# A change to a kernel

A Trainium2 kernel in Tile. Each change is traced through the code before it is run; then its result is given, and at the end why.

## The inputs

From the reference program:

~~~python
D_MODEL = 1024
BATCH = 1
SEQ = 1024
DEPTH = 1
GRID_W = 64
CTX_LEN = 256
NA_HEADS = 8
NA_DH = 64
NA_W = NA_HEADS * NA_DH
NA_KH = 8
NA_KW = 16
GDN_HEADS = 4
GDN_DK = 128
GDN_DV = 128
GDN_W = GDN_HEADS * GDN_DV
GDN_QKV_W = 2 * GDN_HEADS * GDN_DK + GDN_W
GDN_CHUNK = 64
CONV_K = 5
ROPE_AXIS_DIM = GDN_DK // 2
ROPE_BASE = 10000.0
EPS = 1e-6
MIX_W = NA_W + GDN_W
IN_WIDTHS = (NA_W, NA_W, NA_W, NA_W, GDN_QKV_W, GDN_W, 2 * GDN_HEADS, 2 * GDN_HEADS)
IN_DIM = sum(IN_WIDTHS)
IN_SPLITS = tuple(int(s) for s in np.cumsum(IN_WIDTHS)[:-1])
kernel_name = 'hybrid_natten_gdn_diffusion_block'
_drawn_inputs = setup_inputs
def setup_inputs(seed: int = 0) -> dict:
    key = jax.random.key(seed)
    ks = jax.random.split(key, 16)
    f32 = jnp.float32
    nrm = lambda kk, shape, s: jax.random.normal(kk, shape, f32) * s
    x = nrm(ks[0], (BATCH, SEQ, D_MODEL), 1.0)
    c = nrm(ks[1], (BATCH, D_MODEL), 1.0)
    ctx = nrm(ks[2], (BATCH, CTX_LEN, D_MODEL), 1.0)
    c_ctx = nrm(ks[3], (D_MODEL,), 1.0)
    w_ada = nrm(ks[4], (DEPTH, D_MODEL, 3 * D_MODEL), 0.5 * D_MODEL ** -0.5)
    b_ada = nrm(ks[5], (DEPTH, 3 * D_MODEL), 0.01)
    g_pre = 1.0 + nrm(ks[6], (DEPTH, D_MODEL), 0.02)
    g_post = 1.0 + nrm(ks[7], (DEPTH, D_MODEL), 0.02)
    w_in = nrm(ks[8], (DEPTH, D_MODEL, IN_DIM), D_MODEL ** -0.5)
    conv_w = nrm(ks[9], (DEPTH, CONV_K, GDN_QKV_W), CONV_K ** -0.5)
    rpb = nrm(ks[10], (DEPTH, NA_HEADS, 2 * NA_KH - 1, 2 * NA_KW - 1), 0.1)
    A_log = jnp.log(jax.random.uniform(ks[11], (DEPTH, 2, GDN_HEADS), f32, 1.0, 16.0))
    dt = jnp.exp(jax.random.uniform(ks[12], (DEPTH, 2, GDN_HEADS), f32,
                                    math.log(1e-3), math.log(1e-1)))
    dt_bias = dt + jnp.log(-jnp.expm1(-dt))
    gdn_norm_w = 1.0 + nrm(ks[13], (DEPTH, GDN_DV), 0.02)
    w_out = nrm(ks[14], (DEPTH, MIX_W, D_MODEL), MIX_W ** -0.5)
    return {'x': x, 'c': c, 'ctx': ctx, 'c_ctx': c_ctx, 'w_ada': w_ada, 'b_ada': b_ada,
            'g_pre': g_pre, 'g_post': g_post, 'w_in': w_in, 'conv_w': conv_w, 'rpb': rpb,
            'A_log': A_log, 'dt_bias': dt_bias, 'gdn_norm_w': gdn_norm_w, 'w_out': w_out}
def setup_inputs(seed=0):
    import zlib
    import numpy as np
    out = dict(_drawn_inputs(seed))
    spreads = {}
    factors = {'b_ada': 4.821, 'g_pre': 6.551, 'g_post': 8.0, 'rpb': 8.0, 'gdn_norm_w': 8.0}
    for name, (base, spread) in spreads.items():
        noise = np.random.default_rng([zlib.crc32(name.encode()), seed]).standard_normal(out[name].shape)
        drawn = base * np.exp(spread * noise) if base else spread * noise
        out[name] = jnp.asarray(drawn.astype(out[name].dtype))
    for name, factor in factors.items():
        out[name] = (out[name] * factor).astype(out[name].dtype)
    return out
~~~

## The kernel

This version passes the check below. Parts that the changes do not touch are left out, as marked.

~~~python
import math
from contextlib import ExitStack
import ml_dtypes
import numpy as np
import concourse.bass as bass
import concourse.tile as tile
from concourse import mybir
from concourse._compat import with_exitstack
F32 = mybir.dt.float32
F32R = mybir.dt.float32r
I32 = mybir.dt.int32
AF = mybir.ActivationFunctionType
ALU = mybir.AluOpType
AX = mybir.AxisListType
PSUM = bass.MemoryType.PSUM
DRAM = bass.MemoryType.DRAM
P = 128
D = 1024
S = 1024
CT = 256
KC = 8
EPS = 1e-6
NEG = -1.0e30
NCOLS = (24, 32, 32, 24)
KCOL0 = (0, 8, 24, 40)
GCOL0 = (8, 0, 0, 0)
CTYPE = (0, 1, 1, 2)
GW = 497
RPB_FRONT = 136
RPB_LEN = 136 + 3720 + 136
SKEW = RPB_LEN + 240
# ... lines 32 to 39 left out
    for rt in range(2):
# ... lines 41 to 44 left out
        for ct in (0, 1, 3):
# ... lines 46 to 70 left out
MOFF = {}
# ... lines 72 to 76 left out
MTOT = _o
def layout_inputs(inp):
# ... lines 79 to 96 left out
    return {k: np.ascontiguousarray(v) for k, v in arrays.items()}
def bc(ap, shape):
    return ap.to_broadcast(shape)
W_ORDER = [3, 0, 1, 2, 4, 5, 6, 7]
M_TAGS = {3: ("k", "v"), 7: ("kt", "kt")}
class K:
    def __init__(self, tc, I, out, dbg=None):
        self.tc, self.nc, self.I, self.out = tc, tc.nc, I, out
        self.dbg = dbg or {}
        self.na_first = None
        self.gate = None
    def load(self, dst, src, gate=None):
        r = self.nc.sync.dma_start(dst, src)
        self.last_load = r.ins.name
        gate = gate or self.gate
        if gate:
            self.tc.add_manual_dep(r.ins, gate, mybir.DependencyInfo(mybir.DependencyClass.NoSync,
                                   mybir.DependencyReason.DATA), reason="order of loads")
    def dump(self, name, ap):
        if name in self.dbg:
            self.nc.sync.dma_start(self.dbg[name], ap)
    def rsqrt(self, pool, x, n, tag):
        nc = self.nc
        y = pool.tile([P, n], F32, name=f"rq_y_{tag}", tag=f"rq_y{n}")
        t = pool.tile([P, n], F32, name=f"rq_t_{tag}", tag=f"rq_t{n}")
        nc.vector.tensor_scalar(t.bitcast(I32), x.bitcast(I32), 1, None, ALU.logical_shift_right)
        nc.vector.tensor_scalar(y.bitcast(I32), t.bitcast(I32), -1.0, float(0x5F3759DF), ALU.mult, ALU.add)
        for _ in range(3):
            nc.vector.tensor_tensor(t, y, y, ALU.mult)
            nc.vector.scalar_tensor_tensor(t, t, -0.5, x, ALU.mult, ALU.mult)
            nc.vector.scalar_tensor_tensor(y, t, 1.5, y, ALU.add, ALU.mult)
        return y
    def setup(self, ctx):
        tc, nc, I = self.tc, self.nc, self.I
        self.cp = ctx.enter_context(tc.tile_pool(name="cp", bufs=1, side="left"))
        self.dp = ctx.enter_context(tc.tile_pool(name="dp", bufs=1, space=DRAM))
        cp = self.cp
        c128 = cp.tile([P, 3 * P + 2], F32, name="c128")
# ... lines 135 to 139 left out
        self.cols = cp.tile([P, 117], F32, name="cols")
        self.gg_dram = self.dp.tile([1, D], F32, name="gg_dram")
        self.nwh = cp.tile([P, 1], F32, name="nwh")
        self.ones = cp.tile([P, 1], F32, name="ones")
        nc.gpsimd.memset(self.ones, 1.0)
    def phase0(self):
        tc, nc, I = self.tc, self.nc, self.I
        cp = self.cp
        self.hh = self.hp.tile([P, KC, S], F32R, name="hh")
        self.hl = self.hp.tile([P, KC, S], F32R, name="hl")
        self.chh = self.hp.tile([P, KC, CT], F32R, name="chh")
        self.chl = self.hp.tile([P, KC, CT], F32R, name="chl")
        np_, vp, ps = self.np, self.vp, self.ps
        self.v_dram = self.dp.tile([4, 64, 4, 512], F32, name="v_dram")
        self.gates = np_.tile([P, 10, 16], F32, name="gates")
        self.vcx = np_.tile([P, 2, 512], F32, name="vcx")
        with tc.tile_pool(name="p0", bufs=1, side="right", reuse_waits="tile") as p0:
            vt = p0.tile([P, P], F32, name="vt")
            nc.sync.dma_start(vt[:117], I["vecs"])
            pv = ps.tile([P, 512], F32, name="pv", tag="ta", bufs=3)
# ... lines 160 to 163 left out
            th = p0.tile([P, 16], F32, name="th")
            sc = self.sc = self.np.tile([P, 8, 32], F32, name="sc")
# ... lines 166 to 170 left out
            ss = p0.tile([P, 10], F32, name="ss")
            raw = p0.tile([P, KC, 512], F32, name="raw")
            xt = {}
            def load_x(t):
                x = p0.tile([P, D], F32, name=f"x{t}", tag="x", bufs=5)
                src = I["cx"][t * P:(t + 1) * P, :] if t < 2 else I["x"][(t - 2) * P:(t - 1) * P, :]
                self.load(x, src)
                sq = p0.tile([P, D], F32, name=f"sq{t}", tag="sq", bufs=1)
                nc.scalar.activation(sq, x, AF.Square, accum_out=ss[:, t:t + 1])
                xt[t] = x
            def norm_group(ts):
                n = len(ts)
                for t in ts:
                    if t not in xt:
                        load_x(t)
                var = p0.tile([P, 4], F32, name=f"var{ts[0]}", tag="var", bufs=2)
                nc.vector.tensor_scalar(var[:, :n], ss[:, ts[0]:ts[0] + n], 1.0 / D, EPS, ALU.mult, ALU.add)
                if n < 4:
                    nc.vector.memset(var[:, n:4], 1.0)
                r = self.rsqrt(p0, var, 4, f"x{ts[0]}")
                for i, t in enumerate(ts):
                    nc.vector.tensor_scalar(xt[t], xt[t], r[:, i:i + 1], None, ALU.mult)
            def turn(ts, k):
                pt = ps.tile([P, 512], F32, name=f"pt{ts[0]}_{k}", tag=("ta", "tb")[k % 2], bufs=3 - k % 2)
                for i, t in enumerate(ts):
                    nc.tensor.transpose(pt[:, i * P:(i + 1) * P], xt[t][:, k * P:(k + 1) * P], self.ident)
                return pt
            def modulate(src, hi, lo, k, w):
                m = hi.shape[-1]
                rw = raw[:, k, :m]
                nc.vector.tensor_scalar(rw, src, am[:, k, w:w + 1], ab[k // 4][:, 0, k % 4, w:w + 1],
                                        ALU.mult, ALU.add)
                nc.scalar.copy(hi, rw)
                eng = nc.gpsimd if k % 2 else nc.vector
                eng.tensor_tensor(lo, rw, hi.bitcast(F32), ALU.subtract)
# ... lines 206 to 209 left out
            am = p0.tile([P, 8, 2], F32, name="am")
            ab = []
            for hf in range(2):
                par = [ps.tile([P, 512], F32, name=f"par{hf}{n}", tag="pj", bufs=3) for n in range(2)]
                for k2 in range(4):
                    wt = p0.tile([P, 2, 2, 512], F32, name=f"wada{hf}{k2}", tag="wada", bufs=3)
# ... lines 216 to 226 left out
                rows = p0.tile([P, 2, 512], F32, name=f"rows{hf}", tag="rows", bufs=1)
                nc.vector.tensor_copy(rows[:, 0, :], par[0])
                nc.scalar.copy(rows[:, 1, :], par[1])
                pa = ps.tile([P, 512], F32, name=f"pa{hf}", tag="pj", bufs=3)[:, :16].rearrange(
# ... lines 231 to 234 left out
                abh = p0.tile([P, 2, 4, 2], F32, name=f"ab{hf}")
# ... lines 236 to 260 left out
        self.g_dram = self.dp.tile([P, SKEW], F32, name="g_dram")
        gd = self.g_dram[:, :]
# ... lines 263 to 266 left out
    def res_gate(self, cv, ps, q):
        nc, I = self.nc, self.I
        n = 256 * q
        st = lambda nm: self.wp.tile([P, 512], F32, name=nm, tag="st", bufs=4)
        acc = cv.tile([P, 256], F32, name=f"gacc{q}", tag="gacc", bufs=1)
# ... lines 272 to 286 left out
        pg = ps.tile([P, 512], F32, name=f"pg{q}", tag="ta", bufs=3)
# ... lines 288 to 291 left out
    def load_w(self, pool, c0, n, tag, bufs=(3, 4, 4), halves=2, load=None):
# ... lines 293 to 295 left out
        for kh in range(halves):
            wt = lambda c, dt, nb: pool.tile([P, 528], dt, name=f"w{c}_{tag}_{kh}", tag=f"w{c}", bufs=nb)[
# ... lines 298 to 311 left out
    def mm_chan(self, ps, w, hh, hl, t0, n, perm=False):
        nc = self.nc
        his, los = w
        for k in range(KC):
            wh, wl = his[k], los[k]
            xh, xl = hh[:, k, t0:t0 + n], hl[:, k, t0:t0 + n]
            if perm:
                xh, xl = (v.rearrange("p (a t c) -> p t a c", a=8, t=4) for v in (xh, xl))
            nc.tensor.matmul(ps, wh, xh, start=(k == 0), stop=False)
            nc.tensor.matmul(ps, wh, xl, start=False, stop=False)
            nc.tensor.matmul(ps, wl, xh, start=False, stop=(k == KC - 1))
    def mm_tok(self, ps, w, c0, n, xsel):
        nc = self.nc
        his, los = w
        for k in range(KC):
            wh, wl = his[k][:, c0:c0 + n], los[k][:, c0:c0 + n]
            xh, xl = xsel(k)
            nc.tensor.matmul(ps, xh, wh, start=(k == 0), stop=False)
            nc.tensor.matmul(ps, xl, wh, start=False, stop=False)
            nc.tensor.matmul(ps, xh, wl, start=False, stop=(k == KC - 1))
    def nat_tok(self, t):
        return lambda k: (self.hh[:, k, t * P:(t + 1) * P], self.hl[:, k, t * P:(t + 1) * P])
    def ctx_tok(self, t):
        return lambda k: (self.chh[:, k, t * P:(t + 1) * P], self.chl[:, k, t * P:(t + 1) * P])
    def values(self, pool, w, n, tiles):
        nc = self.nc
        m = 264 if n == 0 else 248
        for t in tiles:
            sel = self.nat_tok(t - 2) if t >= 2 else self.ctx_tok(t)
            pv = self.ps.tile([P, 512], F32, name=f"pv{t}_{n}", tag="pj", bufs=3)
            self.mm_tok(pv[:, :264], w, 0, 264, sel)
            if t >= 2:
                vt = self.wp.tile([P, 512], F32, name=f"vt{t}_{n}", tag="st", bufs=4)
                nc.scalar.copy(vt[:, :m], pv[:, :m])
                r = (t - 2) % 2 * 2
                nc.sync.dma_start(self.v_dram[(t - 2) // 2, :, r:r + 2, 264 * n:264 * n + m].rearrange("c r d -> r c d"),
                                  vt[:, :m])
            else:
                nc.scalar.copy(self.vcx[:, t, 264 * n:264 * n + m], pv[:, :m])
            if n:
                nc.vector.tensor_copy(self.gates[:, t, :], pv[:, 248:264])
    def na_proj(self, ap, ps):
        nc = self.nc
        def emit(nm, src, scale, c0):
            n = src.shape[-1]
            hi = self.wp.tile([P, 512], F32R, name=f"sh_{nm}", tag="st", bufs=4)[:, :n]
            lo = self.wp.tile([P, 512], F32R, name=f"sl_{nm}", tag="st", bufs=4)[:, :n]
            nc.scalar.activation(hi, src, AF.Copy, scale=scale)
            nc.vector.scalar_tensor_tensor(lo, src, scale, hi.bitcast(F32), ALU.mult, ALU.subtract)
            nc.sync.dma_start(self.qkh_dram[rows, c0:c0 + n], hi.bitcast(F32))
            nc.sync.dma_start(self.qkl_dram[rows, c0:c0 + n], lo.bitcast(F32))
        for p in range(4):
            rows = slice(P * p, P * p + P)
            w = self.load_w(self.wp, P * p, P, f"nq{p}")
            for gr in range(2):
                pq = ps.tile([P, 512], F32, name=f"pq{p}_{gr}", tag="pj", bufs=3)
# ... lines 368 to 372 left out
            for gr in (2, 0, 1):
                n = 512 if gr < 2 else 256
                pk = ps.tile([P, 512], F32, name=f"pk{p}_{gr}", tag="pj", bufs=3)
# ... lines 376 to 382 left out
    def gate_proj(self, ap, ps, j, c0):
        nc = self.nc
        w = self.load_w(self.wp, c0, P, f"gz{j}")
        for gr in range(2):
            pz = ps.tile([P, 512], F32, name=f"pz{j}_{gr}", tag="pj", bufs=3)
            self.mm_chan(pz, w, self.hh, self.hl, 512 * gr, 512)
            z = self.wp.tile([P, 512], F32, name=f"st_z{j}{gr}", tag="st", bufs=4)
            nc.scalar.activation(z, pz, AF.Tanh, scale=0.5)
            nc.vector.scalar_tensor_tensor(z, z, 1.0, pz, ALU.add, ALU.mult)
            nc.sync.dma_start(self.z_dram[P * j:P * j + P, 512 * gr:512 * gr + 512], z)
            yield
    def na_load(self, na, p):
        nc = self.nc
        if p % 2 == 0:
            na = self.pf
        qhd, qld = self.qkh_dram[:, :], self.qkl_dram[:, :]
        kl = na.tile([P, S + CT], F32, name=f"kl{p}", tag="kl")
        self.load(kl, qld[P * p:P * p + P, S:])
        qk = []
        for hh in range(2):
            r0 = P * p + 64 * hh
            H, L = (slice(0, 64), slice(64, 128)) if hh == 0 else (slice(64, 128), slice(0, 64))
            qs = na.tile([P, S], F32, name=f"qs{p}_{hh}", tag=f"qs{hh}")
            kh = na.tile([P, S + CT], F32, name=f"kh{p}_{hh}", tag=f"kh{hh}")
            self.load(qs[H], qhd[r0:r0 + 64, :S])
            self.load(qs[L], qld[r0:r0 + 64, :S])
            self.load(kh, bass.AP(qhd.tensor, qhd.offset + r0 * (2 * S + CT) + S,
                                          [[0, 2], [2 * S + CT, 64], [1, S + CT]]))
            qk.append(tuple(tuple(v.bitcast(F32R) for v in pr) for pr in ((qs, kh), (qs[H], kl[H]))))
        return qk
    def na_attn(self, na, ps):
        nc = self.nc
        gd = self.g_dram[:, :]
        vd = self.v_dram.rearrange("n c r d -> (c r) n d")
        def load(p):
            qk = self.na_qk.pop(p) if p in self.na_qk else self.na_load(na, p)
            gts = []
            for hh in range(2):
                gt = na.tile([P, GW], F32, name=f"gt{p}_{hh}", tag="gt", bufs=3)
                base = RPB_FRONT + (2 * p + hh) * 465 + 3 * 31 + 7
                self.load(gt, bass.AP(gd.tensor, gd.offset + base, [[SKEW, P], [1, GW]]))
                gts.append(gt)
            vv = na.tile([P, 4, 4, P], F32, name=f"vv{p}", tag="vv", bufs=2)
            for ct in range(4):
                c0, n = 4 * KCOL0[ct], 4 * NCOLS[ct]
                self.load(vv[:n, ct], vd[c0:c0 + n, :, P * p:P * p + P])
            self.na_first = self.na_first or self.last_load
            zs = na.tile([P, S], F32, name=f"zs{p}", tag="zs", bufs=1)
            self.load(zs, self.z_dram[P * p:P * p + P, :])
            self.na_last = self.last_load
            return qk, gts, vv, zs
        nxt = load(0)
        for p in range(4):
            qk, gts, vv, zs = nxt
            for rt in range(2):
                sums = na.tile([P, 4, 2, 2], F32, name=f"sums{p}_{rt}", tag="sums", bufs=2)
                po = ps.tile([P, 4, P], F32, name=f"po{p}_{rt}", tag="po", bufs=1)
                for ct in range(4):
                    self.na_unit(na, ps, p, rt, ct, qk, vv, gts, self.mk, sums, po)
                    if p < 3 and (rt, ct) == (0, 1):
                        self.gate = self.scan_loads if p == 0 else None
                        nxt = load(p + 1)
                        self.gate = None
                    yield
                zv = zs[:, 512 * rt:512 * rt + 512].rearrange("p (a t c) -> p a t c", a=8, t=4)
                nc.vector.tensor_tensor(zv, po.rearrange("p t (a c) -> p a t c", a=8), zv, ALU.mult)
                rs = na.tile([P, 8], F32, name=f"rs{p}_{rt}", tag="rs", bufs=2)
                nc.vector.tensor_tensor(rs.rearrange("p (a b) -> p a b", a=4), sums[:, :, :, 0], sums[:, :, :, 1],
                                        ALU.add)
                nc.vector.tensor_scalar(rs, rs, 2.0, None, ALU.mult)
                nc.vector.reciprocal(rs, rs)
                rb = na.tile([P, 8, 64], F32, name=f"rb{p}_{rt}", tag="rb", bufs=1)
                nc.gpsimd.tensor_copy(rb, bc(rs.unsqueeze(2), [P, 8, 64]))
                pt = ps.tile([P, 512], F32, name=f"prt{p}_{rt}", tag="sl", bufs=2)
                for ct in range(4):
                    nc.tensor.transpose(pt[:, ct * P:(ct + 1) * P],
                                        rb[:, 2 * ct:2 * ct + 2, :].rearrange("p a b -> p (a b)"), self.ident)
                nc.vector.tensor_tensor(zv, pt.rearrange("p (t a c) -> p a t c", t=4, a=8), zv, ALU.mult)
            if p < 3:
                self.load(self.m_dram[P * p:P * p + P, :], zs)
            else:
                self.split_m(3, zs)
            if p == 2:
                self.w_out_early(self.pf, [("kl", 10), ("qs0", 8), ("qs1", 8), ("kh0", 10), ("kh1", 10)])
                self.w_out_early(self.g3, [("o", 8)])
    def w_out_early(self, pool, tags):
        for tag, n in tags:
            w = pool.tile([P, n, P], F32, name=f"wo_{tag}{len(self.wos)}", tag=tag, bufs=1 if pool is self.pf else 2).rearrange(
                "p t c -> p (t c)")
            for o in range(0, n * P - D + 1, D):
                self.wos.append(w[:, o:o + D])
                if len(self.wos) % 2 == 0:
                    self.split_w(W_ORDER[len(self.wos) // 2 - 1], *self.wos[-2:])
    def split_w(self, k, hi, lo):
        nc = self.nc
        hr, lr = hi.bitcast(F32R), lo.bitcast(F32R)
        for o in range(0, D, 512):
            raw = self.g3.tile([P, 512], F32, name=f"wor{k}_{o}", tag="wor", bufs=2)
            self.load(raw, self.I["w_out"][k * P:(k + 1) * P, o:o + 512], self.na_last)
            nc.scalar.copy(hr[:, o:o + 512], raw)
            nc.gpsimd.tensor_tensor(lr[:, o:o + 512], raw, hi[:, o:o + 512], ALU.subtract)
        self.wo[k] = (hr, lr)
    def split_m(self, k, z):
        nc = self.nc
        hi, lo = (self.g3.tile([P, 10, P], F32, name=f"m{c}{k}", tag=tag, bufs=2).rearrange("p t c -> p (t c)")[
            :, :D] for c, tag in zip("hl", M_TAGS[k]))
        nc.scalar.copy(hi.bitcast(F32R), z)
        nc.vector.tensor_tensor(lo.bitcast(F32R), z, hi, ALU.subtract)
        self.ms[k] = (hi.bitcast(F32R), lo.bitcast(F32R))
    def na_unit(self, na, ps, p, rt, ct, qk, vv, gts, mk, sums, po):
# ... lines 493 to 498 left out
        for hh in range(2):
# ... lines 500 to 502 left out
            gm = na.tile([P, 384], F32, name=f"gm{p}_{u}_{hh}", tag="gm", bufs=2)
            nc.gpsimd.tensor_tensor(gm[:, :n].rearrange("p (n c r) -> p n c r", c=nco, r=4), gv,
                                    mk[:, mo:mo + n].rearrange("p (n c r) -> p n c r", c=nco, r=4), ALU.add)
            pcb = ps.tile([P, 512], F32, name=f"pc{p}_{u}_{hh}", tag="sc", bufs=2)
            pl = ps.tile([P, 512], F32, name=f"pl{p}_{u}_{hh}", tag="sl", bufs=2)
# ... lines 508 to 515 left out
            mi = na.tile([P, 1], F32, name=f"mi{p}_{u}_{hh}", tag="mi", bufs=4)
            nm = na.tile([P, 1], F32, name=f"nm{p}_{u}_{hh}", tag="nm", bufs=4)
            pt = na.tile([P, 640], F32, name=f"pt{p}_{u}_{hh}", tag="pt", bufs=3)
# ... lines 519 to 524 left out
            tl = na.tile([P, 384], F32, name=f"tl{p}_{u}_{hh}", tag="tl", bufs=4)
# ... lines 526 to 529 left out
            tcx = na.tile([P, 2, P], F32, name=f"tcx{p}_{u}_{hh}", tag="tcx", bufs=4)
# ... lines 531 to 542 left out
    def phase2(self):
        tc, nc, I = self.tc, self.nc, self.I
        ps = self.ps
        with tc.tile_pool(name="cv", bufs=1, side="right", reuse_waits="tile") as cv:
            rope = cv.tile([P, 2, 8, 64], F32, name="rope")
            nc.sync.dma_start(rope, I["rope"])
            done = None
            for h in range(4):
# ... lines 551 to 559 left out
                for t0 in (0, 2, 6):
                    n = 2 if t0 == 0 else 4
                    pt = ps.tile([P, 4, P], F32, name=f"vtp{h}_{t0}", tag="tb", bufs=2)
# ... lines 563 to 565 left out
                    vs = cv.tile([P, 4, P], F32, name=f"vs{h}_{t0}", tag="tok", bufs=3)
# ... lines 567 to 573 left out
    def conv(self, cv, ps, chunk, tag, has_ctx):
        nc = self.nc
        w = self.load_w(self.wp, 2048 + P * chunk, P, f"g{tag}")
        xp = cv.tile([P, 1286], F32, name=f"xp_{tag}", tag="xp", bufs=2)
        acc = cv.tile([P, 1282], F32, name=f"acc_{tag}", tag="acc", bufs=5)
# ... lines 579 to 583 left out
        if has_ctx:
            pc = ps.tile([P, 512], F32, name=f"gpc_{tag}", tag="pj", bufs=3)
            self.mm_chan(pc[:, :CT], w, self.chh, self.chl, 0, CT)
            nc.scalar.copy(xp[:, 2:258], pc[:, :CT])
        for gr in range(2):
            pl = ps.tile([P, 512], F32, name=f"gpl_{tag}{gr}", tag="pj", bufs=3)
# ... lines 590 to 600 left out
    def col(t):
        return t * P if t < 2 else t * P + 2
    def qk_tok(self, cv, ps, h, qa, ka, rope):
        nc, col = self.nc, self.col
        kq = cv.tile([P, 18, P], F32, name=f"kq{h}", tag="kq", bufs=2)
        for which, acc in ((1, qa), (0, ka)):
            groups = ((2, 4), (6, 4)) if which else ((0, 2), (2, 4), (6, 4))
            first, m = groups[0][0], 10 - 2 * which
            ss = cv.tile([P, m], F32, name=f"ss{h}{which}", tag=f"ss{which}", bufs=2)
            pts = []
            for t0, n in groups:
                pt = ps.tile([P, 4, P], F32, name=f"tp{h}_{which}_{t0}", tag="ta", bufs=3)
                for t in range(t0, t0 + n):
                    nc.tensor.transpose(pt[:, t - t0, :], acc[:, col(t):col(t) + P], self.ident)
                for t in range(n):
                    sq = cv.tile([P, P], F32, name=f"sq{h}_{which}{t0 + t}", tag="sq", bufs=1)
# ... lines 617 to 623 left out
            for (t0, n), pt in zip(groups, pts):
                tok = cv.tile([P, 4, P], F32, name=f"tok{h}_{which}_{t0}", tag="tok", bufs=3)
                nc.vector.tensor_tensor(tok[:, :n, :], pt[:, :n, :],
                                        bc(r[:, t0 - first:t0 - first + n].unsqueeze(2), [P, n, P]), ALU.mult)
                if t0:
                    rot = cv.tile([P, 4, P], F32, name=f"rot{h}_{which}{t0}", tag="sr", bufs=2)
# ... lines 630 to 638 left out
                pb = ps.tile([P, 4, P], F32, name=f"tb{h}_{which}_{t0}", tag="tb", bufs=2)
# ... lines 640 to 647 left out
    def gate_prep(self, vp, ps):
        tc, nc, I = self.tc, self.nc, self.I
        gt = self.gates
        T = lambda nm, pool=vp: pool.tile([P, 4, 2, 10], F32, name=nm)
        cp = self.cp
        gv = lambda lo: gt[:, :, lo:lo + 8].rearrange("p t (d h) -> p h d t", d=2)
        sm = vp.tile([P, 2, 4, 2], F32, name="sm")
# ... lines 655 to 679 left out
        ea = vp.tile([P, 4, 2], F32, name="ea")
        nc.scalar.activation(ea, sm[:, 0], AF.Exp)
        nc.vector.scalar_tensor_tensor(v8(g), v8(y), -1.0, b8(ea), ALU.mult, ALU.mult)
        pg = ps.tile([P, 512], F32, name="pgc", tag="ta", bufs=3)
# ... lines 684 to 696 left out
        pgt = ps.tile([P, 512], F32, name="pgt", tag="ta", bufs=3)
        nc.tensor.transpose(pgt[:80, :P], fl(gc), self.ident)
        gct = vp.tile([80, P], F32, name="gct")
        nc.vector.tensor_copy(gct, pgt[:80, :P])
        self.gc_dram = self.dp.tile([80, P], F32, name="gc_dram")
        nc.sync.dma_start(self.gc_dram, gct)
    def delta_front(self, g3, ps, h, kq):
        nc = self.nc
        gcd = self.gc_dram[:, :]
        for t0 in range(0, 10, 2):
            em = g3.tile([P, 2, 2, P], F32, name=f"em{h}_{t0}", tag="em", bufs=2)
            nc.sync.dma_start(em, bass.AP(gcd.tensor, gcd.offset + (20 * h + t0) * P, [[0, P], [10 * P, 2], [1, 2 * P]]))
            if t0:
                eq = g3.tile([P, 2, 2, P], F32, name=f"eq{h}_{t0}", tag="eq", bufs=2)
# ... lines 711 to 718 left out
            pk = ps.tile([P, 2, 2, P], F32, name=f"pk{h}_{t0}", tag="ta", bufs=3)
# ... lines 720 to 725 left out
            pm = g3.tile([P, 2, 2, P], F32, name=f"pm{h}_{t0}", tag="pm", bufs=2)
            qe = g3.tile([P, 2, 2, P], F32, name=f"qe{h}_{t0}", tag="qe", bufs=2) if t0 else None
# ... lines 728 to 738 left out
    def inv_load(self, g3, h):
        nc = self.nc
        ab = g3.tile([80, 32, 32], F32, name=f"ab{h}", tag="ab", bufs=2)
        pd = self.pm_dram[h][:, :, :, :]
        for d in range(2):
            for b in range(4):
                r0 = 40 * d + 10 * b
                nc.sync.dma_start(ab[r0:r0 + 10], bass.AP(pd.tensor, pd.offset + 32 * b * 20 * P + d * 10 * P + 32 * b,
                                                          [[P, 10], [20 * P, 32], [1, 32]]))
        return ab
    def inv_blocks(self, g3, hs, abs_):
        nc = self.nc
        vbs, tbs = [], []
        engs = (nc.vector, nc.vector)
        for h in hs:
            vb = g3.tile([80, 32, 32], F32, name=f"vb{h}", tag="vb", bufs=2)
            nc.gpsimd.memset(vb, 0.0)
            vf = vb.rearrange("p a b -> p (a b)")
            nc.gpsimd.memset(bass.AP(vb.tensor, vf.offset, [list(vf.ap[0]), [33, 32]]), 1.0)
            vbs.append(vb)
            tbs.append(g3.tile([80, 256], F32, name=f"tb{h}", tag="tb", bufs=2))
        for m in range(31, 0, -1):
            n = 32 - m
            t3s = [tb[:, :m * n].rearrange("p (a b) -> p a b", a=m) for tb in tbs]
            for eng, ab, vb, t3 in zip(engs, abs_, vbs, t3s):
                eng.tensor_tensor(t3, bc(ab[:, 0:m, m:m + 1], [80, m, n]), bc(vb[:, m:m + 1, m:], [80, m, n]),
                                        ALU.mult)
            for eng, vb, t3 in zip(engs, vbs, t3s):
                eng.tensor_tensor(vb[:, 0:m, m:], vb[:, 0:m, m:], t3, ALU.subtract)
            if m % 3 == 0:
                yield
        yield
        yds = []
        for h, vb in zip(hs, vbs):
            yd = self.dp.tile([80, 32, 32], F32, name=f"yd{h}")
            nc.sync.dma_start(yd, vb)
            yds.append(yd)
        return yds
    def inv_merge(self, g3, ps, h, yd):
        nc = self.nc
        pm = g3.tile([P, 2, 10, P], F32, name=f"pmf{h}", tag="pm", bufs=1)
        nc.sync.dma_start(pm, self.pm_dram[h])
        vd = g3.tile([P, 2, 10, 32], F32, name=f"vd{h}", tag="vd", bufs=1)
        ld = g3.tile([P, 2, 10, 32], F32, name=f"ld{h}", tag="ld", bufs=1)
        for d in range(2):
            for b in range(4):
                r0 = 40 * d + 10 * b
                nc.sync.dma_start(vd[32 * b:32 * b + 32, d, :, :], yd[r0:r0 + 10].rearrange("t j i -> j t i"))
        tm = g3.tile([P, 2, 10, P], F32, name=f"tm{h}", tag="tm", bufs=1)
        xo = g3.tile([P, 10, 64], F32, name=f"xo{h}", tag="xo", bufs=1)
# ... lines 789 to 792 left out
        for b in range(4):
            sl = slice(32 * b, 32 * b + 32)
            nc.scalar.copy(tm[sl, 0, :, sl], vd[sl, 0])
            nc.scalar.copy(tm[sl, 1, :, sl], ld[sl, 1])
            cs = slice(32 * (b % 2), 32 * (b % 2) + 32)
            nc.scalar.copy(xo[sl, :, cs], ld[sl, 0] if b < 2 else vd[sl, 1])
        zt = g3.tile([P, 2, 10, 32], F32, name=f"zt{h}", tag="zt", bufs=1)
        for d in range(2):
            pz = ps.tile([P, 10, 32], F32, name=f"tz{h}_{d}", tag="ta", bufs=3)
# ... lines 802 to 810 left out
        for d in range(2):
            for b in (0, 2):
# ... lines 813 to 815 left out
                if up:
                    pu = ps.tile([P, 10, 32], F32, name=f"tu{h}_{d}{b}", tag="tb", bufs=2)
# ... lines 818 to 822 left out
                if lo:
                    pl = ps.tile([P, 10, 32], F32, name=f"tl{h}_{d}{b}", tag="tb", bufs=2)
# ... lines 825 to 830 left out
        z2 = g3.tile([P, 2, 10, 64], F32, name=f"z2{h}", tag="z2", bufs=1)
        A, B = slice(0, 64), slice(64, 128)
        parts = [(d, t0, 5) for t0 in (0, 5) for d in range(2)]
        for d, t0, n in parts:
            pz = ps.tile([P, 8, 64], F32, name=f"tz2{h}_{d}{t0}", tag="ta", bufs=3)
# ... lines 836 to 840 left out
        for d, t0, n in parts:
            pu = ps.tile([P, 8, 64], F32, name=f"tu2{h}_{d}{t0}", tag="tb", bufs=2)
# ... lines 843 to 855 left out
    def delta_scan(self, g3, ps, h):
        nc = self.nc
        tl = lambda nm, n, b: g3.tile([P, n, P], F32, name=f"{nm}{h}", tag=nm, bufs=b)
        k, v, kt_, tm, qe, eq = tl("k", 10, 2), tl("v", 10, 2), tl("kt", 10, 2), tl("tm", 20, 2), tl("qe", 16, 1), tl("eq", 16, 1)
        if h == 0:
            for c in "hl":
                self.wos.append(g3.tile([P, D], F32, name=f"w{c}7"))
# ... lines 863 to 872 left out
        if h == 3:
            self.w_out_early(g3, [("tm", 20)])
        tm, qe, eq = (w.rearrange("p (d t) c -> p d t c", d=2) for w in (tm, qe, eq))
        o = g3.tile([P, 8, P], F32, name=f"o{h}", tag="o", bufs=2)
        order = [list(range(10)), [1, 0] + list(range(9, 1, -1))]
        seen = set()
        st = [None, None]
        chain = [ps.tile([P, 512], F32, name=f"pa{h}_{d}", tag=f"pa{d}", bufs=1)[:, :P] for d in range(2)]
        for i in range(10):
            for d in range(2):
# ... lines 883 to 885 left out
                if i < 9:
                    kd = g3.tile([P, P], F32, name=f"kd{nm}", tag="kdt", bufs=3)
                    nc.scalar.activation(kd, kt_[:, t, :], AF.Copy, scale=self.kd[:, h, d, t:t + 1])
                if d == 1:
                    vb = g3.tile([P, P], F32, name=f"vb{nm}", tag="vbt", bufs=2)
# ... lines 891 to 893 left out
                if i:
                    y = g3.tile([P, P], F32, name=f"y{nm}", tag="yt", bufs=3)
# ... lines 896 to 899 left out
                vn = g3.tile([P, P], F32, name=f"vn{nm}", tag="vnt", bufs=4)
# ... lines 901 to 905 left out
                if i < 9:
                    nc.tensor.matmul(pa, kd, vn, start=True, stop=True)
                    sn = g3.tile([P, P], F32, name=f"s{nm}", tag=f"st{d}", bufs=3)
# ... lines 909 to 913 left out
                if t >= 2:
                    po = ps.tile([P, 4, P], F32, name=f"po{nm}", tag="os", bufs=1)
# ... lines 916 to 927 left out
        zg = g3.tile([P, S], F32, name=f"zg{h}", tag="zg", bufs=1)
        nc.sync.dma_start(zg, self.z_dram[512 + P * h:512 + P * h + P, :])
        sq = g3.tile([P, P], F32, name=f"osq{h}", tag="osq", bufs=1)
        var = g3.tile([P, 8], F32, name=f"ovar{h}", tag="ovar", bufs=2)
# ... lines 932 to 936 left out
        for gr in range(2):
            pt = ps.tile([P, 4, P], F32, name=f"ot{h}_{gr}", tag="os", bufs=1)
# ... lines 939 to 947 left out
    def phase4(self, p4, ps, last):
        nc, I = self.nc, self.I
        g3 = self.g3
        tl = lambda c, k: p4.tile([P, D], F32, name=f"{c}{k}")
        gt = lambda tag, n: g3.tile([P, n, P], F32, name=f"fin{tag}", tag=tag, bufs=2).rearrange("p t c -> p (t c)")
        tm = gt("tm", 20)
        late = dict(zip(W_ORDER[5:], ((tm[:, :D], tm[:, D:2 * D]), (gt("k", 10)[:, :D], gt("v", 10)[:, :D]),
                                      (tl("wh", 7), tl("wl", 7)))))
        for k in W_ORDER:
            if k not in self.ms and k != 7:
                raw = p4.tile([P, D], F32, name=f"mr{k}", tag="raw", bufs=3)
# ... lines 959 to 963 left out
            if k not in self.wo:
# ... lines 965 to 968 left out
        def products(py, t, n, ks):
            tt, nn = slice(t * P, (t + 1) * P), slice(512 * n, 512 * n + 512)
            for k in ks:
                (mh, ml), (wh, wl) = self.ms[k], self.wo[k]
                nc.tensor.matmul(py, mh[:, tt], wh[:, nn], start=(k == W_ORDER[0]), stop=False)
                nc.tensor.matmul(py, ml[:, tt], wh[:, nn], start=False, stop=False)
                nc.tensor.matmul(py, mh[:, tt], wl[:, nn], start=False, stop=(k == W_ORDER[-1]))
        for tg in range(0, 8, 4):
            tns = [(t, n) for t in range(tg, tg + 4) for n in range(2)]
            pys = {}
            new = lambda tn, tag: pys.update({tn: ps.tile([P, 512], F32, name=f"py{tn[0]}_{tn[1]}", tag=tag,
                                                          bufs=banks[tag])})
            rest = W_ORDER
            if tg == 0:
                for tn, tag in zip(tns[:7], tags):
                    new(tn, tag)
                for i, k in enumerate(W_ORDER[:6]):
# ... lines 986 to 988 left out
                    for tn in tns[:7]:
                        products(pys[tn], *tn, [k])
                new(tns[7], "os")
                ggb = g3.tile([P, D], F32, name="ggb", tag="zg", bufs=1)
# ... lines 993 to 995 left out
                xs = [g3.tile([P, 16, P], F32, name=f"fin{c}", tag=c, bufs=1).rearrange("p t c -> p (t c)")
# ... lines 997 to 1006 left out
    def out_tile(self, p4, t, py, ggb, x, y):
        nc, I = self.nc, self.I
        nc.sync.dma_start(x, I["x"][t * P:(t + 1) * P, :])
        ss = p4.tile([P, 2], F32, name=f"yss{t}", tag="yss", bufs=2)
        for n in range(2):
            nc.scalar.activation(y[:, 512 * n:512 * n + 512], py[n], AF.Square, accum_out=ss[:, n:n + 1])
        var = p4.tile([P, 1], F32, name=f"yv{t}", tag="yv", bufs=2)
# ... lines 1014 to 1021 left out
    def phase_a2(self):
        tc, ps = self.tc, self.ps
        with tc.tile_pool(name="a2", bufs=1, side="right", reuse_waits="tile") as ap:
            def projections():
                for h in (2, 3):
                    yield from self.gate_proj(ap, ps, 4 + h, 3584 + P * h)
                pr = self.na_proj(ap, ps)
                for _ in range(5):
                    yield next(pr)
                w = self.load_w(self.wp, [(1024, 264)], 264, "nv0", halves=4)
                for t in range(2, 12, 2):
                    self.values(ap, w, 0, [t % 10, t % 10 + 1])
                    yield
                self.mk = self.pf.tile([P, MTOT], mybir.dt.bfloat16, name="mk")
                self.load(self.mk, self.I["masks"])
                self.na_qk = {0: self.na_load(self.pf, 0)}
                yield from pr
            yds = {}
            def blocks():
                for hs in ((0, 1), (2, 3)):
                    abs_ = [self.inv_load(ap, h) for h in hs]
                    yield
                    ys = yield from self.inv_blocks(ap, hs, abs_)
                    yds.update(zip(hs, ys))
                    yield
            def merges():
                for h in range(4):
                    while h not in yds:
                        yield
                    yield from self.inv_merge(ap, ps, h, yds[h])
                    yield
# ... lines 1053 to 1069 left out
    def phase_b(self):
        tc = self.tc
        g3 = self.g3
        self.wos, self.wo, self.ms = [], {}, {}
        def scans(ps):
            for h in range(4):
                yield from self.delta_scan(g3, ps, h)
        with tc.tile_pool(name="bs", bufs=1, space=PSUM, reuse_waits="tile") as ps:
            sc = scans(ps)
            done = 0
            with tc.tile_pool(name="na", bufs=1, side="right", reuse_waits="tile") as na:
# ... lines 1081 to 1084 left out
            with tc.tile_pool(name="p4", bufs=1, side="right", reuse_waits="tile") as p4:
                self.phase4(p4, ps, sc)
    def run(self):
        tc = self.tc
        with ExitStack() as ctx:
            self.setup(ctx)
            dt = lambda nm, shape: self.dp.tile(shape, F32, name=nm)
# ... lines 1092 to 1098 left out
            self.qkh_dram, self.qkl_dram = (self.dp.tile([512, S + S + CT], F32, name=f"qk{c}_dram") for c in "hl")
            self.z_dram = dt("z_dram", [D, S])
            self.m_dram = dt("m_dram", [D, S])
            with tc.tile_pool(name="np", bufs=1, side="right", reuse_waits="tile") as self.np, ExitStack() as fx:
                with tc.tile_pool(name="wp", bufs=1, side="left", reuse_waits="tile") as self.wp, \
                     tc.tile_pool(name="hp", bufs=1, side="left", reuse_waits="tile") as self.hp, \
                     tc.tile_pool(name="as", bufs=1, space=PSUM, reuse_waits="tile") as self.ps:
                    with tc.tile_pool(name="vp", bufs=1, side="right", reuse_waits="tile") as self.vp:
                        self.phase0()
                    self.phase2()
                    self.pf = fx.enter_context(tc.tile_pool(name="pf", bufs=1, side="right", reuse_waits="tile"))
                    self.phase_a2()
                with tc.tile_pool(name="g3", bufs=1, side="left", reuse_waits="tile") as self.g3:
                    self.phase_b()
@with_exitstack
def hybrid_kernel(ctx, tc, I, out, dbg=None):
    K(tc, I, out, dbg).run()
def kernel(**inputs):
    import concourse.bacc as bacc
    from concourse.bass_utils import run_bass_kernel_spmd
    nc = bacc.Bacc("TRN2", target_bir_lowering=False, num_devices=1)
    arrays = layout_inputs(inputs)
    I = {k: nc.dram_tensor(f"in_{k}", v.shape, mybir.dt.from_np(v.dtype), kind="ExternalInput").ap()
         for k, v in arrays.items()}
    out = nc.dram_tensor("out_y", (S, D), F32, kind="ExternalOutput").ap()
    with tile.TileContext(nc, schedule_with_timeline_sim=True) as tc:
        hybrid_kernel(tc, I, out)
    r = run_bass_kernel_spmd(nc, [{f"in_{k}": v for k, v in arrays.items()}], core_ids=[0])
    return r.results[0]["out_y"].reshape(1, S, D)
~~~

## The check

Each version is built for the chip and then run in the instruction-level simulator with its race detector on. The run must end, and the outputs must be finite and agree with the reference within bounds. A version can fail by a data race, a semaphore race, a deadlock, NaN or inf, wrong values, a read of memory that it has not written, or a refusal by the build. The simulator fills memory that was never written with NaN and refuses most reads of bytes that still belong to an earlier tile. Tile gives a tile its slot at its first write; tiles of one tag take their slots in the order in which the code first writes them, while other ready work may be reordered; a deadlock over slots is found when the kernel is built.

## Change 1, to the kernel above

~~~diff
--- before.py
+++ after.py
@@ -409,23 +409,23 @@
             self.load(kh, bass.AP(qhd.tensor, qhd.offset + r0 * (2 * S + CT) + S,
                                           [[0, 2], [2 * S + CT, 64], [1, S + CT]]))
             qk.append(tuple(tuple(v.bitcast(F32R) for v in pr) for pr in ((qs, kh), (qs[H], kl[H]))))
-        return qk
+        gd = self.g_dram[:, :]
+        gts = []
+        for hh in range(2):
+            gt = na.tile([P, GW], F32, name=f"gt{p}_{hh}", tag=f"gt{hh}")
+            base = RPB_FRONT + (2 * p + hh) * 465 + 3 * 31 + 7
+            self.load(gt, bass.AP(gd.tensor, gd.offset + base, [[SKEW, P], [1, GW]]))
+            gts.append(gt)
+        vv = na.tile([P, 2 * S], F32, name=f"vv{p}", tag="vv").rearrange("p (t n d) -> p t n d", t=4, n=4)
+        vd = self.v_dram.rearrange("n c r d -> (c r) n d")
+        for ct in range(4):
+            c0, n = 4 * KCOL0[ct], 4 * NCOLS[ct]
+            self.load(vv[:n, ct], vd[c0:c0 + n, :, P * p:P * p + P])
+        return qk, gts, vv
     def na_attn(self, na, ps):
         nc = self.nc
-        gd = self.g_dram[:, :]
-        vd = self.v_dram.rearrange("n c r d -> (c r) n d")
         def load(p):
-            qk = self.na_qk.pop(p) if p in self.na_qk else self.na_load(na, p)
-            gts = []
-            for hh in range(2):
-                gt = na.tile([P, GW], F32, name=f"gt{p}_{hh}", tag="gt", bufs=3)
-                base = RPB_FRONT + (2 * p + hh) * 465 + 3 * 31 + 7
-                self.load(gt, bass.AP(gd.tensor, gd.offset + base, [[SKEW, P], [1, GW]]))
-                gts.append(gt)
-            vv = na.tile([P, 4, 4, P], F32, name=f"vv{p}", tag="vv", bufs=2)
-            for ct in range(4):
-                c0, n = 4 * KCOL0[ct], 4 * NCOLS[ct]
-                self.load(vv[:n, ct], vd[c0:c0 + n, :, P * p:P * p + P])
+            qk, gts, vv = self.na_pairs.pop(p) if p in self.na_pairs else self.na_load(na, p)
             self.na_first = self.na_first or self.last_load
             zs = na.tile([P, S], F32, name=f"zs{p}", tag="zs", bufs=1)
             self.load(zs, self.z_dram[P * p:P * p + P, :])
@@ -451,7 +451,7 @@
                                         ALU.add)
                 nc.vector.tensor_scalar(rs, rs, 2.0, None, ALU.mult)
                 nc.vector.reciprocal(rs, rs)
-                rb = na.tile([P, 8, 64], F32, name=f"rb{p}_{rt}", tag="rb", bufs=1)
+                rb = na.tile([P, 640], F32, name=f"rb{p}_{rt}", tag="pt", bufs=3)[:, :512].rearrange("p (a b) -> p a b", a=8)
                 nc.gpsimd.tensor_copy(rb, bc(rs.unsqueeze(2), [P, 8, 64]))
                 pt = ps.tile([P, 512], F32, name=f"prt{p}_{rt}", tag="sl", bufs=2)
                 for ct in range(4):
@@ -464,7 +464,6 @@
                 self.split_m(3, zs)
             if p == 2:
                 self.w_out_early(self.pf, [("kl", 10), ("qs0", 8), ("qs1", 8), ("kh0", 10), ("kh1", 10)])
-                self.w_out_early(self.g3, [("o", 8)])
     def w_out_early(self, pool, tags):
         for tag, n in tags:
             w = pool.tile([P, n, P], F32, name=f"wo_{tag}{len(self.wos)}", tag=tag, bufs=1 if pool is self.pf else 2).rearrange(
@@ -736,54 +735,51 @@
             nc.sync.dma_start(self.pm_dram[h][:, :, t0:t0 + 2, :], pm)
             if t0:
                 nc.sync.dma_start(self.qe_dram[h][:, :, t0 - 2:t0, :], qe)
-    def inv_load(self, g3, h):
-        nc = self.nc
-        ab = g3.tile([80, 32, 32], F32, name=f"ab{h}", tag="ab", bufs=2)
-        pd = self.pm_dram[h][:, :, :, :]
-        for d in range(2):
-            for b in range(4):
-                r0 = 40 * d + 10 * b
-                nc.sync.dma_start(ab[r0:r0 + 10], bass.AP(pd.tensor, pd.offset + 32 * b * 20 * P + d * 10 * P + 32 * b,
-                                                          [[P, 10], [20 * P, 32], [1, 32]]))
+    def inv_load(self, g, ab):
+        nc = self.nc
+        chunks = range(12 * g, min(12 * g + 12, 32))
+        n = 10 * len(chunks)
+        ab = ab[:n].rearrange("p (a b) -> p a b", a=32)
+        for i, c in enumerate(chunks):
+            h, d, b = c // 8, c // 4 % 2, c % 4
+            pd = self.pm_dram[h][:, :, :, :]
+            nc.sync.dma_start(ab[10 * i:10 * i + 10],
+                              bass.AP(pd.tensor, pd.offset + 32 * b * 20 * P + d * 10 * P + 32 * b,
+                                      [[P, 10], [20 * P, 32], [1, 32]]))
         return ab
-    def inv_blocks(self, g3, hs, abs_):
-        nc = self.nc
-        vbs, tbs = [], []
-        engs = (nc.vector, nc.vector)
-        for h in hs:
-            vb = g3.tile([80, 32, 32], F32, name=f"vb{h}", tag="vb", bufs=2)
-            nc.gpsimd.memset(vb, 0.0)
+    def inv_blocks(self, gs, abs_, vbs, tbs):
+        nc = self.nc
+        vbs = [vb[:ab.shape[0]].rearrange("p (a b) -> p a b", a=32) for ab, vb in zip(abs_, vbs)]
+        for vb in vbs:
             vf = vb.rearrange("p a b -> p (a b)")
+            nc.gpsimd.memset(vf, 0.0)
             nc.gpsimd.memset(bass.AP(vb.tensor, vf.offset, [list(vf.ap[0]), [33, 32]]), 1.0)
-            vbs.append(vb)
-            tbs.append(g3.tile([80, 256], F32, name=f"tb{h}", tag="tb", bufs=2))
         for m in range(31, 0, -1):
             n = 32 - m
-            t3s = [tb[:, :m * n].rearrange("p (a b) -> p a b", a=m) for tb in tbs]
-            for eng, ab, vb, t3 in zip(engs, abs_, vbs, t3s):
-                eng.tensor_tensor(t3, bc(ab[:, 0:m, m:m + 1], [80, m, n]), bc(vb[:, m:m + 1, m:], [80, m, n]),
+            t3s = [tb[:ab.shape[0], :m * n].rearrange("p (a b) -> p a b", a=m) for ab, tb in zip(abs_, tbs)]
+            for ab, vb, t3 in zip(abs_, vbs, t3s):
+                r = ab.shape[0]
+                nc.vector.tensor_tensor(t3, bc(ab[:, 0:m, m:m + 1], [r, m, n]), bc(vb[:, m:m + 1, m:], [r, m, n]),
                                         ALU.mult)
-            for eng, vb, t3 in zip(engs, vbs, t3s):
-                eng.tensor_tensor(vb[:, 0:m, m:], vb[:, 0:m, m:], t3, ALU.subtract)
+            for vb, t3 in zip(vbs, t3s):
+                nc.vector.tensor_tensor(vb[:, 0:m, m:], vb[:, 0:m, m:], t3, ALU.subtract)
             if m % 3 == 0:
                 yield
         yield
-        yds = []
-        for h, vb in zip(hs, vbs):
-            yd = self.dp.tile([80, 32, 32], F32, name=f"yd{h}")
-            nc.sync.dma_start(yd, vb)
-            yds.append(yd)
-        return yds
-    def inv_merge(self, g3, ps, h, yd):
+        for g, vb in zip(gs, vbs):
+            self.yd[g] = self.dp.tile([vb.shape[0], 32, 32], F32, name=f"yd{g}")
+            nc.sync.dma_start(self.yd[g], vb)
+    def inv_merge(self, g3, ps, h):
         nc = self.nc
         pm = g3.tile([P, 2, 10, P], F32, name=f"pmf{h}", tag="pm", bufs=1)
         nc.sync.dma_start(pm, self.pm_dram[h])
-        vd = g3.tile([P, 2, 10, 32], F32, name=f"vd{h}", tag="vd", bufs=1)
-        ld = g3.tile([P, 2, 10, 32], F32, name=f"ld{h}", tag="ld", bufs=1)
+        vd = g3.tile([P, 2, 10, 32], F32, name=f"vd{h}", tag="vd", bufs=2)
+        ld = g3.tile([P, 2, 10, 32], F32, name=f"ld{h}", tag="ld", bufs=2)
         for d in range(2):
             for b in range(4):
-                r0 = 40 * d + 10 * b
-                nc.sync.dma_start(vd[32 * b:32 * b + 32, d, :, :], yd[r0:r0 + 10].rearrange("t j i -> j t i"))
+                g, i = divmod(8 * h + 4 * d + b, 12)
+                nc.sync.dma_start(vd[32 * b:32 * b + 32, d, :, :],
+                                  self.yd[g][10 * i:10 * i + 10].rearrange("t j i -> j t i"))
         tm = g3.tile([P, 2, 10, P], F32, name=f"tm{h}", tag="tm", bufs=1)
         xo = g3.tile([P, 10, 64], F32, name=f"xo{h}", tag="xo", bufs=1)
         nc.gpsimd.memset(tm, 0.0)
@@ -792,8 +788,8 @@
         nc.vector.transpose(ld.rearrange("p d t c -> p (d t c)"), vd.rearrange("p d t c -> p (d t c)"))
         for b in range(4):
             sl = slice(32 * b, 32 * b + 32)
-            nc.scalar.copy(tm[sl, 0, :, sl], vd[sl, 0])
-            nc.scalar.copy(tm[sl, 1, :, sl], ld[sl, 1])
+            nc.gpsimd.tensor_copy(tm[sl, 0, :, sl], vd[sl, 0])
+            nc.gpsimd.tensor_copy(tm[sl, 1, :, sl], ld[sl, 1])
             cs = slice(32 * (b % 2), 32 * (b % 2) + 32)
             nc.scalar.copy(xo[sl, :, cs], ld[sl, 0] if b < 2 else vd[sl, 1])
         zt = g3.tile([P, 2, 10, 32], F32, name=f"zt{h}", tag="zt", bufs=1)
@@ -870,10 +866,10 @@
         self.gate = None
         if h == 0:
             self.scan_loads = self.last_load
-        if h == 3:
-            self.w_out_early(g3, [("tm", 20)])
         tm, qe, eq = (w.rearrange("p (d t) c -> p d t c", d=2) for w in (tm, qe, eq))
         o = g3.tile([P, 8, P], F32, name=f"o{h}", tag="o", bufs=2)
+        if h == 3:
+            self.w_out_early(g3, [("o", 8), ("tm", 20)])
         order = [list(range(10)), [1, 0] + list(range(9, 1, -1))]
         seen = set()
         st = [None, None]
@@ -952,16 +948,17 @@
         gt = lambda tag, n: g3.tile([P, n, P], F32, name=f"fin{tag}", tag=tag, bufs=2).rearrange("p t c -> p (t c)")
         tm = gt("tm", 20)
         late = dict(zip(W_ORDER[5:], ((tm[:, :D], tm[:, D:2 * D]), (gt("k", 10)[:, :D], gt("v", 10)[:, :D]),
-                                      (tl("wh", 7), tl("wl", 7)))))
+                                      (None, None))))
+        raws = self.pf.tile([P, 2 * S], F32, name="mr", tag="vv")
         for k in W_ORDER:
             if k not in self.ms and k != 7:
-                raw = p4.tile([P, D], F32, name=f"mr{k}", tag="raw", bufs=3)
+                raw = raws[:, D * (k % 2):D * (k % 2) + D]
                 mh, ml = (tl(c, k).bitcast(F32R) for c in ("mh", "ml"))
                 nc.sync.dma_start(raw, self.m_dram[k * P:(k + 1) * P, :])
                 nc.scalar.copy(mh, raw)
                 nc.vector.tensor_tensor(ml, raw, mh.bitcast(F32), ALU.subtract)
                 self.ms[k] = (mh, ml)
-            if k not in self.wo:
+            if k not in self.wo and k != 7:
                 self.split_w(k, *late[k])
         banks = {"sc": 2, "sl": 2, "po": 1, "pa0": 1, "pa1": 1, "os": 1}
         tags = [tag for tag, n in banks.items() for _ in range(n)]
@@ -986,6 +983,8 @@
                     if i == 3:
                         for _ in last:
                             pass
+                        self.split_w(7, g3.tile([P, 8, P], F32, name="wh7", tag="o", bufs=2).rearrange(
+                            "p t c -> p (t c)"), tl("wl", 7))
                     for tn in tns[:7]:
                         products(pys[tn], *tn, [k])
                 new(tns[7], "os")
@@ -1032,23 +1031,35 @@
                 for t in range(2, 12, 2):
                     self.values(ap, w, 0, [t % 10, t % 10 + 1])
                     yield
+                ready.append(True)
+                yield from pr
+            self.yd, ready = {}, []
+            buf = lambda nm, tag, n: self.pf.tile([P, n], F32, name=f"{nm}_{tag}", tag=tag)
+            def blocks():
+                for gs, tags in (((0, 1), (("qs0", "kh0"), ("qs1", "kh1"))), ((2,), ("vv",))):
+                    if gs[0] == 0:
+                        at = [buf("ab", a, S) for a, _ in tags]
+                        vt = [buf("vb", v, S) for _, v in tags]
+                        tb = buf("tb", "kl", 512)
+                        tt = [tb[:, 256 * i:256 * i + 256] for i in range(2)]
+                    else:
+                        vv = buf("ab", "vv", 2 * S)
+                        at, vt, tt = [vv[:, :S]], [vv[:, S:]], [buf("tb2", "kl", 256)]
+                    abs_ = [self.inv_load(g, a) for g, a in zip(gs, at)]
+                    yield
+                    yield from self.inv_blocks(gs, abs_, vt, tt)
+                    yield
                 self.mk = self.pf.tile([P, MTOT], mybir.dt.bfloat16, name="mk")
                 self.load(self.mk, self.I["masks"])
-                self.na_qk = {0: self.na_load(self.pf, 0)}
-                yield from pr
-            yds = {}
-            def blocks():
-                for hs in ((0, 1), (2, 3)):
-                    abs_ = [self.inv_load(ap, h) for h in hs]
+                while not ready:
                     yield
-                    ys = yield from self.inv_blocks(ap, hs, abs_)
-                    yds.update(zip(hs, ys))
-                    yield
+                self.na_pairs = {0: self.na_load(None, 0)}
+                yield
             def merges():
                 for h in range(4):
-                    while h not in yds:
+                    while (8 * h + 7) // 12 not in self.yd:
                         yield
-                    yield from self.inv_merge(ap, ps, h, yds[h])
+                    yield from self.inv_merge(ap, ps, h)
                     yield
             pr, gens = projections(), (blocks(), merges())
             credit = [0.0, 0.0]
~~~

### Trace

1. The diff in order.
 - `na_load` now also loads `gt{p}_{hh}` (tags `gt0`, `gt1`) and `vv` (tag `vv`, 2048 floats) and returns three things. `load` reads `self.na_pairs`.
 - `rb` moves from its own tag to tag `pt` (3 slots, 640 floats).
 - The early `o` weight moves from the end of pair 2 to scan 3, after `o3` is declared.
 - `inv_load`, `inv_blocks`: 32 chunks of 10 rows in groups of 120, 120 and 80 rows, in borrowed `pf` slots. Results go to `self.yd[g]`.
 - `inv_merge`: `vd`, `ld` with two slots, new row indices, two ScalarE copies moved to GpSimd.
 - `phase4`: `raws` in `pf` tag `vv`; weight 7 is split after the scan is drained, hi half in tag `o`.
 - `phase_a2`: `blocks` owns the masks and the pair 0 load, held back by `ready`.

2. Pair buffers. Is an old pair overwritten or awaited in a circle? `if p % 2 == 0: na = self.pf` puts pairs 0 and 2 in `pf`, 1 and 3 in `na`, one slot each. Pair 1 loads at pair 0's unit (0,1), into `na`. Pair 2 loads at pair 1's (0,1), after all units of pair 0 in code. Pair 3 loads during pair 2 and waits for pair 1. For these `na_load` buffers, every release precedes its waiter in code. `na_load(None, 0)` never uses `None`, since 0 is even.

3. Pair 0's sources. `blocks` loads it only after `ready.append(True)`. Before that, `projections` takes five `next(pr)` steps, equal to two q groups plus three k groups for p = 0, and `values(..., 0, ...)` runs for tiles 2..9, 0, 1. Those write v columns 0..263; pair 0 reads 0..127. `g_dram` is made in `phase0`. Thus the readers are traced after their writers, and Tile orders them. The emission line after each `pk` is left out, as is the driver that advances the generators; the latter must already finish `merges`, which waits on `blocks`.

4. Views. `vv` is `[P, 2048]` rearranged with t = 4, n = 4, d = 128; `vv[:n, ct]` is `[n, 4, 128]`, matching the `vd` slice. `rb` takes 512 of 640 floats as 8 × 64; the joined `2 * ct:2 * ct + 2` slice is 128 contiguous columns. Could `rb` starve behind `pt` tiles? `na_unit` makes two per unit, in code before `rb`, and nothing is handed out of it in the printed lines; some of its lines are left out.

5. Chunks. For c = 0: h 0, d 0, b 0. For c = 13: h 1, d 1, b 1, group 1, row 10. For c = 31: h 3, d 1, b 3, group 2, rows 70..79. `inv_merge` uses `divmod(8 * h + 4 * d + b, 12)`, the same mapping. The guard `(8 * h + 7) // 12` gives 0, 1, 1, 2. Head 1 spans groups 0 and 1, but groups 0 and 1 are both stored in one loop with no yield. Head 3 uses chunks 24..31, group 2 only.

6. Elimination. `ab` and `vb` are 1024 floats per row; at m = 31 the product is 31 elements, at m = 16 it is 256, exactly a `tt` slice, at m = 1 it is 31. For group 2, `vb` is `vv[:, S:]`; `vf.offset` carries the offset 1024 and `vf.ap[0]` the row stride, so the diagonal ends at 33·31 = 1023 inside the half. All operands start at partition 0, which avoids the differing-quadrant hazard that the Trainium skill's VectorE page describes.

7. Borrowed slots. Tag `kl`: `tb`, `tb2`, then `kl0`; 512 floats fit in 1280. Tags `qs*` hold 1024 and `kh*` 1280, against 1024 needed. Tag `vv`: `ab_vv`, `vv0`, `vv2`, `mr`. The pair 0 loads wait for the `yd` stores, issued earlier in code. No circle appears.

8. Merge copies. `nc.gpsimd.tensor_copy(tm[sl, 0, :, sl], vd[sl, 0])` copies `[32, 10, 32]`, SBUF to SBUF. The Trainium skill's GPSIMD page bars PSUM only, and `tensor_copy` is among its operations. The preceding `memset` of `tm` and the copy work partition for partition, and the VectorE write of `ld` is a tracked dependency.

9. Tag `o`, two slots. Is there a slot deadlock? In scan 3 `o` is declared first, but `w_out_early` writes before `o3`'s first write, so the order is o0, o1, o2, `wo_o`, o3, `wh7`. `wo_o` takes the slot freed by o1, `o3` the one freed by o2; `yield from` ends scan 2 before scan 3 begins. `wo_o` lives to the last product. `wh7` needs o3's slot: its `split_w` comes after `for _ in last: pass`, when every o3 reader is in code. Would rotation instead demand `wo_o`'s slot? Slots come from a free pool, so the free one serves.

10. Weight count. Scan 0 appends two, `pf` gives five (a 10-tile or 8-tile tag yields one each), `o` one, `tm` two: 2 + 5 + 1 + 2 = 10, five pairs, W_ORDER 3, 0, 1, 2, 4. If scan 3 starts before pair 2 ends, the pairs form differently but still number five. `late` covers 5, 6, 7, and 7 is skipped by `k != 7`. Weight 7 is last in `W_ORDER`, so it is set at i = 3, before any product of index 7. The other use, in left-out lines, follows that loop.

11. `raws`. Keys 0, 1, 2, 4, 5, 6 use halves 0, 1, 0, 0, 1, 0; reuse waits on the copies by overlap tracking. `pf` stays open through `fx` until `phase_b` ends.

12. Load gates. `na_first` still names pair 0's last `vv` load: no other `self.load` comes between it and `load(0)`. It is emitted earlier, and so is every use of `ab_vv`, whose slot it takes, so here an order edge to it cannot close a cycle.

13. Space, in bytes per partition. `pf` grows by 8192 + 2·1988 = 12168. `a2` loses 2·(4096 + 4096 + 1024) = 18432 and gains 2·2560 = 5120, a net fall of 13312. `na` loses 1988 + 8192 + 2048 = 12228. `p4` loses 3·4096 + 4096 = 16384. Each phase shrinks; with 32-byte rounding (1988 to 2016) `pf` plus `na` still falls by 32.

14. Weighing. No fault is established. The riskiest new access is `wh7` in tag `o` beside the long-lived `wo_o`; `for _ in last: pass` ahead of it closes it. Next is pair 0's load, closed by `ready`. The left-out driver and `na_unit` leave some doubt. The forecast is a pass.

Verdict before the run: it passes the check (chance of passing: 84 in 100).

### Result

The version passed the check.

## Why change 1 passed

A near version produced NaN or inf:

~~~text
NonfiniteError: v_dram_118 has 12288 nan elements, 25%
~~~

From that version to this one:

~~~diff
--- before.py
+++ after.py
@@ -1032,6 +1032,7 @@
                     self.values(ap, w, 0, [t % 10, t % 10 + 1])
                     yield
+                ready.append(True)
                 yield from pr
-            self.yd = {}
+            self.yd, ready = {}, []
             buf = lambda nm, tag, n: self.pf.tile([P, n], F32, name=f"{nm}_{tag}", tag=tag)
             def blocks():
@@ -1051,4 +1052,6 @@
                 self.mk = self.pf.tile([P, MTOT], mybir.dt.bfloat16, name="mk")
                 self.load(self.mk, self.I["masks"])
+                while not ready:
+                    yield
                 self.na_pairs = {0: self.na_load(None, 0)}
                 yield
~~~

The easiest break is in `blocks`: it emits pair 0's load while another generator, `projections`, is still writing that load's sources. `while not ready: yield` keeps it right, because `ready.append(True)` stands after the loop of `self.values(ap, w, 0, ...)`. Tile orders a read only after writes that the code has already emitted. A load emitted earlier gets no dependency on a later write and reads unwritten DRAM. This rule follows from Tile's tracking of accesses in code order.

The near version differs only in the `ready` lines. Its message gives 12288 NaN at 25%, so the operand has 49152 elements. That is 96 × 4 × 128, the source of `self.load(vv[:n, ct], vd[c0:c0 + n, :, P * p:P * p + P])` with `NCOLS` 24, `ct` 0 or 3, likely the first. A quarter is one of the four `n` blocks, and `values` writes block `(t - 2) // 2` with one yield per pair of tiles. So `blocks` likely ran after three of the four pairs, with tiles 8 and 9 still to come. The wait also covers pair 0's q and k rows, since the five `next(pr)` steps precede that loop.

The trace in hindsight. The forecast was right. Step 3 decided it: the load comes after `ready.append(True)`, hence after every `v_dram` write it reads.

Step 3 also says the driver "must already finish `merges`, which waits on `blocks`". `merges` waits only for `self.yd`, which is complete before the masks and `self.na_pairs`, so this does not show that pair 0's load is emitted. That part rested on the left-out driver; the pass settles it.

Step 8 says the memset and copy "work partition for partition". Pool cores are counted from the operand's start: for slices at 32, 64 and 96 the copies use other cores than the full memset. Both write the tracked tile `tm`, so Tile orders the copies after the memset with a wait.

Step 4 rested partly on left-out `na_unit` lines; the pass settles its slot doubt, since a deadlock over slots is found at the build.

To carry over. When a load moves into a generator that is interleaved with the one writing its source, check that a flag set after the last needed write holds back its emission, since Tile cannot order a read behind a write not yet emitted.
